# A change to a kernel

A Trainium2 kernel in raw Bass. Each change is traced through the code before it is run; then its result is given, and at the end why.

## The inputs

From the reference program:

~~~python
D_MODEL = 1024
BATCH = 1
SEQ = 128
DEPTH = 2
DEC_BATCH = 1
DEC_SEQ = 256
PAST_LEN = 128
GRID_W = 64
N_HEADS = 8
N_KV_HEADS = 2
HEAD_DIM = 64
GQA_GROUP = N_HEADS // N_KV_HEADS
AXIS_ROPE_DIM = HEAD_DIM // 2
ROPE_THETA = 10000.0
Q_BLOCK = 128
ATT_Q = N_HEADS * HEAD_DIM
ATT_KV = N_KV_HEADS * HEAD_DIM
CONV_CH = 512
CONV_K = 31
FOURIER_GROUPS = 4
FOURIER_GROUP_CH = 128
FOURIER_CH = FOURIER_GROUPS * FOURIER_GROUP_CH
SGU_GROUPS = 4
SGU_GROUP_CH = 128
SGU_CH = SGU_GROUPS * SGU_GROUP_CH
CHUNK = 128
FFN_DIM = 2816
N_SUBLAYERS = 3
N_MOD = 3 * N_SUBLAYERS
EVEN_IN = ATT_Q + 2 * ATT_KV + 2 * CONV_CH
EVEN_OUT = ATT_Q + CONV_CH
ODD_IN = FOURIER_CH + 2 * SGU_CH
ODD_OUT = FOURIER_CH + SGU_CH
N_EVEN = (DEPTH + 1) // 2
N_ODD = DEPTH // 2
RMS_EPS = 1e-6
LN_EPS = 1e-5
kernel_name = 'hybrid_diffusion_prefix_trunk_step'
_drawn_inputs = setup_inputs
def setup_inputs(seed: int = 0) -> dict:
    key = jax.random.key(seed)
    ks = jax.random.split(key, 25)
    def nrm(k, shape, s):
        return jax.random.normal(k, shape, jnp.float32) * s
    return {
        'x_prompt': nrm(ks[0], (BATCH, SEQ, D_MODEL), 1.0),
        'x_sample': nrm(ks[1], (DEC_BATCH, DEC_SEQ, D_MODEL), 1.0),
        'cache_k': nrm(ks[2], (DEC_BATCH, N_EVEN, PAST_LEN, N_KV_HEADS, HEAD_DIM), 1.0),
        'cache_v': nrm(ks[3], (DEC_BATCH, N_EVEN, PAST_LEN, N_KV_HEADS, HEAD_DIM), 1.0),
        'c': nrm(ks[4], (DEC_BATCH, D_MODEL), 1.0),
        'c_ctx': nrm(ks[5], (D_MODEL,), 1.0),
        'w_mod': nrm(ks[6], (DEPTH, D_MODEL, N_MOD * D_MODEL), 0.3 * D_MODEL ** -0.5),
        'b_mod': nrm(ks[7], (DEPTH, N_MOD * D_MODEL), 0.01),
        'norm_g': 1.0 + nrm(ks[8], (DEPTH, N_SUBLAYERS, D_MODEL), 0.05),
        'ffn_w_in': nrm(ks[9], (DEPTH, 2, D_MODEL, 2 * FFN_DIM), D_MODEL ** -0.5),
        'ffn_w_out': nrm(ks[10], (DEPTH, 2, FFN_DIM, D_MODEL), FFN_DIM ** -0.5),
        'ev_w_in': nrm(ks[11], (N_EVEN, D_MODEL, EVEN_IN), D_MODEL ** -0.5),
        'ev_w_out': nrm(ks[12], (N_EVEN, EVEN_OUT, D_MODEL), EVEN_OUT ** -0.5),
        'q_norm_g': 1.0 + nrm(ks[13], (N_EVEN, HEAD_DIM), 0.05),
        'k_norm_g': 1.0 + nrm(ks[14], (N_EVEN, HEAD_DIM), 0.05),
        'conv_w': nrm(ks[15], (N_EVEN, CONV_K, CONV_CH), CONV_K ** -0.5),
        'conv_b': nrm(ks[16], (N_EVEN, CONV_CH), 0.01),
        'conv_norm_g': 1.0 + nrm(ks[17], (N_EVEN, CONV_CH), 0.05),
        'conv_norm_b': nrm(ks[18], (N_EVEN, CONV_CH), 0.01),
        'od_w_in': nrm(ks[19], (N_ODD, D_MODEL, ODD_IN), D_MODEL ** -0.5),
        'od_w_out': nrm(ks[20], (N_ODD, ODD_OUT, D_MODEL), ODD_OUT ** -0.5),
        'sgu_norm_g': 1.0 + nrm(ks[21], (N_ODD, SGU_CH), 0.05),
        'sgu_norm_b': nrm(ks[22], (N_ODD, SGU_CH), 0.01),
        'sgu_w': nrm(ks[23], (N_ODD, SGU_GROUPS, CHUNK, CHUNK), CHUNK ** -0.5),
        'sgu_b': 1.0 + nrm(ks[24], (N_ODD, SGU_GROUPS, CHUNK), 0.01),
    }
def setup_inputs(seed=0):
    import zlib
    import numpy as np
    out = dict(_drawn_inputs(seed))
    spreads = {}
    factors = {'cache_k': 8.0,
     'cache_v': 8.0,
     'b_mod': 3.836,
     'q_norm_g': 8.0,
     'conv_b': 8.0,
     'conv_norm_g': 8.0,
     'conv_norm_b': 8.0,
     'sgu_norm_g': 8.0,
     'sgu_norm_b': 8.0,
     'sgu_b': 8.0}
    for name, (base, spread) in spreads.items():
        noise = np.random.default_rng([zlib.crc32(name.encode()), seed]).standard_normal(out[name].shape)
        drawn = base * np.exp(spread * noise) if base else spread * noise
        out[name] = __import__('jax').numpy.asarray(drawn.astype(out[name].dtype))
    for name, factor in factors.items():
        out[name] = (out[name] * factor).astype(out[name].dtype)
    return out
~~~

## The kernel

This version passes the check below. Parts that the changes do not touch are left out, as marked.

~~~python
from contextlib import ExitStack
import numpy as np
import concourse.bass as bass
import concourse.mybir as mybir
FP32 = mybir.dt.float32
F32R = mybir.dt.float32r
ALU = mybir.AluOpType
ACT = mybir.ActivationFunctionType
AX = mybir.AxisListType
P = 128
D_MODEL, CTX, LAT, PAST = 1024, 128, 256, 128
TOK = CTX + LAT
TT = TOK // P
SEGS = [(0, 0, CTX), (1, CTX, TOK)]
KT = D_MODEL // P
FFN = 2816
FT = FFN // P
HEADS, KV_HEADS, HD = 8, 2, 64
QT = HEADS * HD // P
GRID_W, THETA = 64, 10000.0
CONV_CH, CONV_K = 512, 31
CT = CONV_CH // P
PADW = CONV_K // 2
PAD_AT = [PADW, 2 * PADW + CTX]
PAD_N = 3 * PADW + TOK
CONV_N = PAD_N - (CONV_K - 1)
CONV_AT = [0, CTX + PADW]
N_MOD = 9
N_SUB = 6
MODT = N_MOD * KT
RMS_EPS, LN_EPS = 1e-6, 1e-5
EARLY_TAPS = 3
POOL_TILES, TAP_BUFS = [0, 3], 2
DVE_TILES = [1, 2]
RING = 4
MRING = 3
TRING = 3
STEP_TILES = [1, 2, 1, 2]
UNIT = 2048
HALF = UNIT // 2
FFN_OUT_UNITS = FT // 2
FFN_UNITS = FT + FFN_OUT_UNITS
M0_UNITS, M1_UNITS = 11, 10
_sizes = [FFN_UNITS, M0_UNITS, FFN_UNITS, FFN_UNITS, M1_UNITS, FFN_UNITS]
UNIT0 = [sum(_sizes[:i]) for i in range(6)]
UNITS = sum(_sizes)
PAIR = 2 * P
PAIR_TILES = 2
LOOPS = (FT - 2) // RING
FIRST_TILES = KT * PAIR_TILES
MOD_TILES = 2 * MODT - FIRST_TILES
TILES_BEFORE = {0: TRING, 2: 0, 3: 0, 5: 2}
TILE_LOOPS = {0: LOOPS, 2: LOOPS, 3: LOOPS, 5: 1}
TILES_OUT = {0: [2] * 7 + [1, 0, 0], 2: [1, 1] + [0] * 8, 3: [2] * 5 + [0] * 5, 5: [0] * 10}
TILE0, _t = {}, 0
for _s in (0, 2, 3, 5):
    TILE0[_s] = _t
    _t += TILES_BEFORE[_s] + sum(STEP_TILES) * TILE_LOOPS[_s] + sum(TILES_OUT[_s])
assert _t == MOD_TILES and len(STEP_TILES) == RING and sum(STEP_TILES) % TRING == 0
LAYER_PAIRS = MODT // PAIR_TILES
FFN_OF = {0: (0, 0), 2: (0, 1), 3: (1, 0), 5: (1, 1)}
COND_ROWS = 32
A_BMOD, A_NORM_G, A_ROWS = 0, MODT, MODT + N_SUB * KT
B_BMOD, B_CONV_B = 0, MODT
B_CN_G, B_CN_B, B_SN_G, B_SN_B = (B_CONV_B + CT * i for i in range(1, 5))
B_QG = B_CONV_B + 5 * CT
B_KG, B_ROWS = B_QG + 1, B_QG + 2
R_SWAP, R_COS, R_SIN, R_N = 0, P, P + LAT, P + 2 * LAT
F_CH, F_LAT, F_CTX, F_N = 0, 2 * P, 2 * P + 4 * LAT, 2 * P + 4 * LAT + 2 * P
def shape_constants():
    ident = np.eye(P, dtype=np.float32)
# ... lines 72 to 74 left out
    half = HD // 2
# ... lines 76 to 78 left out
    sin = np.repeat(np.sin(ang), 2, axis=1).T * np.tile([-1.0, 1.0], half)[:, None]
    rope = np.concatenate([swap, np.tile(cos, (2, 1)), np.tile(sin, (2, 1))], axis=1)
    def dft(n):
        a = 2 * np.pi * (np.outer(np.arange(n), np.arange(n)) % n) / n
        return np.cos(a), np.sin(a)
# ... lines 84 to 87 left out
    return (ident, np.ascontiguousarray(rope, dtype=np.float32), np.ascontiguousarray(fourier, dtype=np.float32))
def weight_units(ffn_w_in, ffn_w_out, ev_w_in, ev_w_out, od_w_in, od_w_out):
    units = np.empty((UNITS, P, 2, HALF), np.float32)
    def column_tiles(u, w, tiles):
        for h, t in enumerate(tiles):
            units[u, :, h] = w[:, t * P:(t + 1) * P].reshape(KT, P, P).transpose(1, 0, 2).reshape(P, HALF)
    def out_block(u, w, kt0, d0):
        for h in range(2):
            block = w[(kt0 + 2 * h) * P:(kt0 + 2 * h + 2) * P, d0 * P:(d0 + 4) * P]
            units[u, :, h] = block.reshape(2, P, 4 * P).transpose(1, 0, 2).reshape(P, HALF)
# ... lines 98 to 105 left out
    tiles = [(a0, a0 + CT), (a0 + 1, a0 + CT + 1), (4, 5), (0, 1), (2, 3), (a0 + 2, a0 + CT + 2), (a0 + 3, a0 + CT + 3)]
# ... lines 107 to 115 left out
def modulation_pairs(w_mod):
    w = w_mod[0, :, 0:2 * D_MODEL].reshape(KT, P, 2, KT, P).transpose(3, 1, 0, 2, 4)
    return np.ascontiguousarray(w, dtype=np.float32).reshape(KT, P, UNIT)
def columns(*vectors):
    return np.ascontiguousarray(np.concatenate([np.asarray(v, np.float32).reshape(-1, P) for v in vectors]).T)
def modulation_rows(w_mod):
    w = w_mod.transpose(0, 2, 1).reshape(2 * MODT, P, D_MODEL)[FIRST_TILES:]
    return np.ascontiguousarray(w, dtype=np.float32)
def build(nc, cache_k, cache_v, c, c_ctx, sgu_w, sgu_b, k_ident, k_rope, k_fourier, w_units, w_pairs, w_rows,
          x_cols, cond_cols, cols_a, cols_b, conv_cols, y_cols, new_cache_k, new_cache_v):
    ctx = ExitStack()
    with ctx:
        def sb(name, shape, dt=FP32, stack=ctx):
            return stack.enter_context(nc.sbuf_tensor(name, shape, dt))
        def sem(name):
            return ctx.enter_context(nc.semaphore(name))
# ... lines 132 to 134 left out
        w_lo = sb("w_lo", [P, RING, UNIT], F32R)
        w_hi = sb("w_hi", [P, RING, UNIT], F32R)
        m_raw = sb("m_raw", [P, MRING, UNIT])
        x = sb("x", [P, KT, TOK])
        a_hi = sb("a_hi", [P, KT, TOK], F32R)
        a_lo = sb("a_lo", [P, KT, TOK], F32R)
        ident = sb("ident", [P, P])
        ones = sb("ones", [P, P])
# ... lines 143 to 164 left out
        n_sq = sb("n_sq", [P, KT, TOK], stack=r)
        n_diag = sb("n_diag", [P, TT, P], stack=r)
        n_acc = sb("n_acc", [P, TOK], stack=r)
# ... lines 168 to 207 left out
        ps = ctx.enter_context(nc.psum_tensor("ps", [P, 8, 512], FP32))
        raw_in = [sem(f"raw_in{i}") for i in range(RING)]
        hi_done = sem("hi_done")
        lo_done = sem("lo_done")
        unit_done = sem("unit_done")
        pair_in = [sem(f"pair_in{k}") for k in range(KT)]
        mod_used = sem("mod_used")
        tile_in = [sem(f"tile_in{i}") for i in range(TRING)]
        half_used, tile_used = sem("half_used"), sem("tile_used")
        rows_in, silu_rows = sem("rows_in"), sem("silu_rows")
        part_copied = sem("part_copied")
        cols_done = sem("cols_done")
        first_mods = sem("first_mods")
        const_in, cond_in, x_in = sem("const_in"), sem("cond_in"), sem("x_in")
        vectors_in = sem("vectors_in")
        setup = sem("setup")
        pick_ready = sem("pick_ready")
        cond_ready = sem("cond_ready")
        x_ready = sem("x_ready")
        y_done = sem("y_done")
        sq_done, stat_done, ms_done, root_done, diag_done, bc_done = (
            sem(n) for n in ("sq_done", "stat_done", "ms_done", "root_done", "diag_done", "bc_done"))
        full_done, a_hi_done, a_ready = sem("full_done"), sem("a_hi_done"), sem("a_ready")
# ... lines 231 to 256 left out
        def slot(u):
            return u % RING
        def probs(m):
            return e_sig if m % 2 else prob
        def conv_sum():
            return rot[:].rearrange("p a b -> p (a b)")[:, 0:CONV_N]
        def mod_rows(b):
            return m_raw[:, b // 2, b % 2 * D_MODEL:(b % 2 + 1) * D_MODEL]
        def cond_row(cnd):
            return mod_rows(TRING + cnd)
        def row_products():
            return mod_rows(TRING + 2)
        def first_pair(k):
            return m_raw[:, k, :] if k < MRING else p_raw[:, k - MRING, :]
        @block.sync
        def _(sp):
            def load_unit(u, i=0):
                sp.wait_ge(unit_done, u + 1 + RING * i)
                sp.dma_start(w_raw[:, slot(u), :].unsqueeze(1),
                             w_units[bass.ds(u + i * RING, 1)].rearrange("u p n -> p u n")).then_inc(raw_in[slot(u)], 16)
            def load_pair(k):
                sp.dma_start(first_pair(k), w_pairs[k]).then_inc(pair_in[k], 16)
            def load_tile(n, i=0):
                if n >= TRING:
                    sp.wait_ge(tile_used, n - TRING + 1 + sum(STEP_TILES) * i)
                sp.dma_start(mod_rows(n % TRING).unsqueeze(1),
                             w_rows[bass.ds(n + sum(STEP_TILES) * i, 1)].rearrange("t p n -> p t n")
                             ).then_inc(tile_in[n % TRING], 16)
            def load_ffn(s):
                u0, n = UNIT0[s], TILE0[s]
                if s == 0:
                    load_pair(0)
                    load_unit(u0)
                    load_unit(u0 + 1)
                    for k in range(1, KT):
                        load_pair(k)
                    load_unit(u0 + 2)
                    for dst, src in ((vec_b[:], cols_b), (conv_wt[:], conv_cols)):
                        sp.dma_start(dst, src).then_inc(vectors_in, 16)
                    sp.wait_ge(mod_used, MRING)
                    for cnd, src in enumerate((c_ctx.unsqueeze(0), c)):
                        sp.dma_start(cond_row(cnd), src.to_broadcast([P, D_MODEL])).then_inc(rows_in, 16)
                else:
                    load_unit(u0)
                    load_unit(u0 + 1)
                    load_unit(u0 + 2)
                for _ in range(TILES_BEFORE[s]):
                    load_tile(n)
                    n += 1
                done = 0
                for rounds, with_tiles in ((TILE_LOOPS[s], True), (LOOPS - TILE_LOOPS[s], False)):
                    if rounds:
                        with sp.Fori(0, rounds) as i:
                            for b in range(RING):
                                load_unit(u0 + 3 + RING * done + b, i)
                                if with_tiles:
                                    for t in range(STEP_TILES[b]):
                                        load_tile(n + sum(STEP_TILES[:b]) + t, i)
                        done += rounds
                n += sum(STEP_TILES) * TILE_LOOPS[s]
                for j, tiles in enumerate(TILES_OUT[s]):
                    load_unit(u0 + FT + 1 + j)
                    for _ in range(tiles):
                        load_tile(n)
                        n += 1
            sp.dma_start(cond_raw[:], cond_cols).then_inc(cond_in, 16)
            sp.dma_start(ident[:], k_ident).then_inc(const_in, 16)
            sp.dma_start(vec_a[:], cols_a).then_inc(vectors_in, 16)
            sp.dma_start(x[:], x_cols).then_inc(x_in, 16)
            load_ffn(0)
            u = UNIT0[1]
            for n in range(5):
                load_unit(u + n)
            sp.wait_ge(a_ready, 2 * KT)
            sp.wait_ge(unit_done, RING + UNIT0[1])
            for dst, src in ((rope[:], k_rope), (ck_nat[:], cache_k[0, 0].rearrange("t g d -> t (g d)")),
                             (v_nat[:, TT, :], cache_v[0, 0].rearrange("t g d -> t (g d)"))):
                sp.dma_start(dst, src).then_inc(e_in, 16)
            for n in range(5, M0_UNITS):
                load_unit(u + n)
# ... lines 337 to 339 left out
            for j in range(M1_UNITS):
                load_unit(u + j)
                if j == 3:
                    sp.wait_ge(a_ready, 5 * KT)
                    sp.wait_ge(unit_done, RING + u)
                    for dst, src in ((fourier[:], k_fourier), (ws_nat[:], sgu_w[0].rearrange("g p q -> p g q"))):
                        sp.dma_start(dst, src).then_inc(o_in, 16)
                    for g in range(CT):
                        sp.dma_start(bs[:, g, :], sgu_b[0, g:g + 1, :].to_broadcast([P, P])).then_inc(o_in, 16)
            load_ffn(5)
            for d in range(KT):
                sp.wait_ge(x_ready, KT * N_SUB + d + 1)
                sp.dma_start(y_cols[:, d, :], x[:, d, :]).then_inc(out_done, 16)
            sp.wait_ge(out_done, 16 * KT)
            sp.wait_ge(cache_out, 32)
        @block.gpsimd
        def _(pool):
            nc.gpsimd.memset(cond[:], 0.0).then_inc(setup, 1)
            nc.gpsimd.memset(ones[:], 1.0).then_inc(setup, 1)
            nc.gpsimd.memset(ones_mean[:], 1.0 / CONV_CH).then_inc(setup, 1)
            def add_squares(n):
                for d in range(1, ADDED):
                    pool.wait_ge(sq_done, KT * n + d + 1)
                    if n > 1 or d > 1:
                        pool.wait_ge(acc_done, (ADDED - 1) * (n - 1) + d - 1)
                    first = n_sq[:, 0, :] if d == 1 else n_acc[:]
                    nc.gpsimd.tensor_tensor(n_acc[:], first, n_sq[:, d, :], ALU.add).then_inc(acc_done, 1)
# ... lines 367 to 384 left out
            def add_channel_squares(m, sq):
                for j in range(1, CT):
                    pool.wait_ge(ln_sq, CT * m + j + 1)
                    if m or j > 1:
                        pool.wait_ge(ln_added, (CT - 1) * m + j - 1)
                    nc.gpsimd.tensor_tensor(sq[:, 0, :], sq[:, 0, :], sq[:, j, :], ALU.add).then_inc(ln_added, 1)
# ... lines 391 to 406 left out
        def _(act):
# ... lines 408 to 413 left out
            def split(u, i=0):
                act.wait_ge(raw_in[slot(u)], 16 * (u // RING + 1) + 16 * i)
                act.wait_ge(unit_done, u + 1 + RING * i)
                nc.scalar.activation(w_hi[:, slot(u), :], w_raw[:, slot(u), :], ACT.Copy).then_inc(hi_done, 1)
            def preload(n, func):
                nc.scalar.activation(warm[:, n:n + 1], ones[:, 0:1], func)
            def norm_stats(n):
                preload(n, ACT.Sqrt)
                for d in range(KT):
                    act.wait_ge(x_ready, KT * n + d + 1)
                    nc.scalar.activation(n_sq[:, d, :], x[:, d, :], ACT.Square).then_inc(sq_done, 1)
                act.wait_ge(ms_done, n + 1)
                nc.scalar.activation(stat[:, 4:4 + TT], stat[:, 0:TT], ACT.Sqrt).then_inc(root_done, 1)
            def norm(n, d0=0, d1=KT):
                for d in range(d0, d1):
                    for cnd, lo, hi in SEGS:
                        act.wait_ge(full_done, 2 * (KT * n + d) + cnd + 1)
                        nc.scalar.activation(a_hi[:, d, lo:hi], n_full[:, d, lo:hi], ACT.Identity,
                                             bias=m_shift[:, n, d, cnd:cnd + 1]).then_inc(a_hi_done, 1)
            def ffn(s):
                u0, f = UNIT0[s], FFN_AT[s]
                def step(t, b, i):
                    if u0 + t:
                        split(u0 + t + 2, i)
                    act.wait_ge(unit_done, RING + u0 + t + 1 + RING * i)
                    act.wait_ge(h_ready, FT * f + t + 1 + RING * i)
                    nc.scalar.activation(glu[:, 0, :], ps[:, 2 * b, 0:TOK], ACT.Silu).then_inc(silu_done, 1)
                    act.wait_ge(prod_done, RING + FT * f + t + 1 + RING * i)
                    nc.scalar.activation(h_hi[:, bass.ds(t + RING * i, 1), :], glu[:],
                                         ACT.Copy).then_inc(h_hi_done, 1)
                step(0, 0, 0)
                step(1, 1, 0)
                with act.Fori(0, LOOPS) as i:
                    for b in range(RING):
                        step(2 + b, (2 + b) % RING, i)
                split(u0 + FT + 2)
                ahead = min(FFN_UNITS - FT - 2, UNITS - (u0 + FT + 3))
                with act.Fori(0, ahead // RING) as i:
                    for b in range(RING):
                        split(u0 + FT + 3 + b, i)
                for b in range(ahead // RING * RING, ahead):
                    split(u0 + FT + 3 + b)
                if s < 5:
                    split(u0 + FFN_UNITS + 1)
            norm_stats(0)
            split(0)
            norm(0, 0, 1)
            split(1)
            norm(0, 1, KT)
            split(2)
            act.wait_ge(rows_in, 32)
            for cnd in range(2):
                nc.scalar.activation(cond_row(cnd), cond_row(cnd), ACT.Silu).then_inc(silu_rows, 1)
            ffn(0)
            norm_stats(1)
            norm(1)
            u = UNIT0[1]
            def sigmoid(n, j):
                act.wait_ge(unit_done, RING + u + n + 1)
                if j >= 2:
                    act.wait_ge(glu_done, j - 1)
                nc.scalar.activation(e_sig[:, j % 2, :], ps[:, GLU_BANK[j] + 1, 0:TOK], ACT.Sigmoid).then_inc(sig_done, 1)
# ... lines 476 to 494 left out
            for n in range(2, 5):
                split(u + n + 2)
                tap_products(0, 6 * n - 8, 6 * n - 2)
                act.wait_ge(unit_done, RING + u + n + 1)
                for h in range(2):
                    m = 2 * (n - 2) + h
# ... lines 501 to 527 left out
            def mix_high(j):
                nc.scalar.activation(a_hi[:, j, :], ps[:, j % 2, 0:TOK], ACT.Copy).then_inc(mix_hi, 1)
# ... lines 530 to 563 left out
            def layer_norm_root(m, src):
                for j in range(CT):
                    act.wait_ge(ln_xc, CT * m + j + 1)
                    nc.scalar.activation(qk_sq[:, j, :] if m == 0 else o_sq[:, j, :], src[:, j, :],
                                         ACT.Square).then_inc(ln_sq, 1)
                act.wait_ge(ln_ms, m + 1)
                nc.scalar.activation(stat_row[:, 0:TT], stat[:, 0:TT], ACT.Sqrt).then_inc(ln_root, 1)
# ... lines 571 to 624 left out
            for g in range(CT):
                act.wait_ge(o_bias, g + 1)
                nc.scalar.activation(a_hi[:, CT + g, :], o_sq[:, g, :], ACT.Copy).then_inc(mix_hi, 1)
            split(u + 9)
            split(u + 10)
# ... lines 630 to 634 left out
        def _(dve):
            self_n = [0]
            def mark(ins):
                ins.then_inc(dve_self, 1)
                self_n[0] += 1
                return self_n[0]
            def split(u, i=0):
                dve.wait_ge(hi_done, u + 1 + RING * i)
                nc.vector.tensor_tensor(w_lo[:, slot(u), :], w_raw[:, slot(u), :], w_hi[:, slot(u), :].bitcast(FP32),
                                        ALU.subtract).then_inc(lo_done, 1)
            def part_copy(k):
                dve.wait_ge(mod_used, k + 1)
                if k >= 2:
                    dve.wait_ge(cols_done, k - 1)
                nc.vector.tensor_copy(mod_part[:, k % 2, :], ps[:, SUM_BANK[k % 2], 0:PAIR]).then_inc(part_copied, 1)
            def first_modulation(k):
                dve.wait_ge(cols_done, k + 1)
                nc.vector.tensor_scalar(m_shift[:, 0, k, :], ps[:, 7, 0:2], vec_a[:, A_BMOD + k:A_BMOD + k + 1], None, ALU.add)
                nc.vector.tensor_scalar(m_scale[:, 0, k, :], ps[:, 7, 2:4], scale_bias[:, k:k + 1],
                                        vec_a[:, A_NORM_G + k:A_NORM_G + k + 1], ALU.add, ALU.mult).then_inc(first_mods, 1)
            def mod_tile(n, i=0):
                step = sum(STEP_TILES)
                dve.wait_ge(tile_in[n % TRING], 16 * (n // TRING + 1) + 16 * (step // TRING) * i)
                if n:
                    dve.wait_ge(half_used, n + step * i)
                for cnd, out, done in ((0, row_products(), half_used), (1, mod_rows(n % TRING), tile_used)):
                    nc.vector.scalar_tensor_tensor(
                        out, mod_rows(n % TRING), 1.0, cond_row(cnd), ALU.mult, ALU.mult,
                        accum_out=mod_cols[:, bass.ds(FIRST_TILES + n + step * i, 1), cnd]).then_inc(done, 1)
            def mod_ready(tiles):
                dve.wait_ge(tile_used, tiles - FIRST_TILES)
            def bias(s, which):
                layer, m = s // 3, 3 * (s % 3) + which
                v, base = (vec_a, A_BMOD) if layer == 0 else (vec_b, B_BMOD)
                return v[:, base + m * KT:base + (m + 1) * KT].unsqueeze(2).to_broadcast([P, KT, 2])
            def raw_mod(s, which):
                t = (s // 3) * MODT + (3 * (s % 3) + which) * KT
                return mod_cols[:, t:t + KT, :]
            def modulation_in(s):
                mod_ready((3 * s + 2) * KT)
                mark(nc.vector.tensor_tensor(m_shift[:, s], raw_mod(s, 0), bias(s, 0), ALU.add))
                dve.wait_ge(dve_self, mark(nc.vector.tensor_tensor(m_scale[:, s], raw_mod(s, 1), bias(s, 1), ALU.add)))
                g = vec_a[:, A_NORM_G + s * KT:A_NORM_G + (s + 1) * KT].unsqueeze(2).to_broadcast([P, KT, 2])
                dve.wait_ge(dve_self, mark(nc.vector.scalar_tensor_tensor(
                    m_scale[:, s], m_scale[:, s], 1.0, g, ALU.add, ALU.mult)))
            def modulation_gate(s):
                mod_ready(3 * (s + 1) * KT)
                n = mark(nc.vector.tensor_tensor(m_gate[:, s], raw_mod(s, 2), bias(s, 2), ALU.add))
                dve.wait_ge(dve_self, n)
                if s % 3 != 1:
                    dve.wait_ge(dve_self, mark(nc.vector.tensor_scalar(m_gate[:, s], m_gate[:, s], 0.5, None, ALU.mult)))
            def residual(s, d):
                for cnd, lo, hi in SEGS:
                    ins = nc.vector.scalar_tensor_tensor(x[:, d, lo:hi], ps[:, d, lo:hi], m_gate[:, s, d, cnd:cnd + 1],
                                                         x[:, d, lo:hi], ALU.mult, ALU.add)
                ins.then_inc(x_ready, 1)
            def norm_stats(n):
                dve.wait_ge(stat_done, n + 1)
                nc.vector.tensor_scalar(stat[:, 0:TT], ps[:, 0, 0:TT], 1.0 / D_MODEL, RMS_EPS,
                                        ALU.mult, ALU.add).then_inc(ms_done, 1)
                dve.wait_ge(root_done, n + 1)
                dve.wait_ge(dve_self, mark(nc.vector.reciprocal(stat[:, 8:8 + TT], stat[:, 4:4 + TT])))
                nc.vector.tensor_tensor(n_diag[:], ident[:].unsqueeze(1).to_broadcast([P, TT, P]),
                                        stat[:, 8:8 + TT].unsqueeze(2).to_broadcast([P, TT, P]), ALU.mult).then_inc(diag_done, 1)
            def scaled(n, d):
                for cnd, lo, hi in SEGS:
                    nc.vector.scalar_tensor_tensor(n_full[:, d, lo:hi], ps[:, BC_BANK[n], lo:hi],
                                                   m_scale[:, n, d, cnd:cnd + 1], x[:, d, lo:hi],
                                                   ALU.mult, ALU.mult).then_inc(full_done, 1)
            def low(n, d):
                for cnd, lo, hi in SEGS:
                    dve.wait_ge(a_hi_done, 2 * (KT * n + d) + cnd + 1)
                    ins = nc.vector.scalar_tensor_tensor(a_lo[:, d, lo:hi], n_full[:, d, lo:hi],
                                                         m_shift[:, n, d, cnd:cnd + 1],
                                                         a_hi[:, d, lo:hi].bitcast(FP32), ALU.add, ALU.subtract)
                ins.then_inc(a_ready, 1)
            def norm(n):
                dve.wait_ge(bc_done, n + 1)
                for d in range(KT + 1):
                    if d < KT:
                        scaled(n, d)
                    if d >= 1:
                        low(n, d - 1)
            def ffn(s):
                u0, f, n = UNIT0[s], FFN_AT[s], TILE0[s]
                def step(t, b, i, tiles):
                    if u0 + t:
                        split(u0 + t + 2, i)
                    dve.wait_ge(silu_done, FT * f + t + 1 + RING * i)
                    nc.vector.tensor_tensor(glu[:, 0, :], glu[:, 0, :], ps[:, 2 * b + 1, 0:TOK],
                                            ALU.mult).then_inc(prod_done, 1)
                    dve.wait_ge(h_hi_done, FT * f + t + 1 + RING * i)
                    nc.vector.tensor_tensor(h_lo[:, bass.ds(t + RING * i, 1), :], glu[:],
                                            h_hi[:, bass.ds(t + RING * i, 1), :].bitcast(FP32),
                                            ALU.subtract).then_inc(h_ready, 1)
                    for tile in tiles:
                        mod_tile(tile, i)
                step(0, 0, 0, [])
                if s == 0:
                    dve.wait_ge(silu_rows, 2)
                step(1, 1, 0, range(n, n + TILES_BEFORE[s]))
                n += TILES_BEFORE[s]
                done = 0
                for rounds, with_tiles in ((TILE_LOOPS[s], True), (LOOPS - TILE_LOOPS[s], False)):
                    if rounds:
                        with dve.Fori(0, rounds) as i:
                            for b in range(RING):
                                at = n + sum(STEP_TILES[:b])
                                step(2 + RING * done + b, (2 + b) % RING, i, range(at, at + STEP_TILES[b] * with_tiles))
                        done += rounds
                n += sum(STEP_TILES) * TILE_LOOPS[s]
                for j, tiles in enumerate(TILES_OUT[s]):
                    if u0 + FT + 2 + j < UNITS:
                        split(u0 + FT + 2 + j)
                    for _ in range(tiles):
                        mod_tile(n)
                        n += 1
                if s < 5:
                    split(u0 + FFN_UNITS + 1)
                modulation_gate(s)
                if s < 5:
                    modulation_in(s + 1)
                for d in range(KT):
                    if d < KT - 1:
                        dve.wait_ge(y_done, (KT - 1) * f + M_Y[s] + d + 1)
                    else:
                        dve.wait_ge(unit_done, RING + u0 + FFN_UNITS)
                    residual(s, d)
            dve.sem_inc(lo_done, RING)
            dve.sem_inc(prod_done, RING)
            dve.sem_inc(h_ready, 1)
            dve.wait_ge(const_in, 16)
            nc.vector.tensor_reduce(mod_pick[:], ident[:].rearrange("p (a b) -> p b a", a=4)[:, 0:2, :], axis=AX.X,
                                    op=ALU.add).then_inc(pick_ready, 1)
            dve.wait_ge(x_in, 16)
            dve.sem_inc(x_ready, KT)
            dve.wait_ge(vectors_in, 16)
            dve.wait_ge(dve_self, mark(nc.vector.tensor_scalar(
                scale_bias[:], vec_a[:, A_BMOD + KT:A_BMOD + 2 * KT], 1.0, None, ALU.add)))
            part_copy(0)
            first_modulation(0)
            norm_stats(0)
            split(0)
            dve.wait_ge(bc_done, 1)
            dve.wait_ge(first_mods, 1)
            scaled(0, 0)
            low(0, 0)
            part_copy(1)
            first_modulation(1)
            split(1)
            for k in range(1, KT):
                dve.wait_ge(first_mods, k + 1)
                scaled(0, k)
                if k + 1 < KT:
                    part_copy(k + 1)
                low(0, k)
                if k + 1 < KT:
                    first_modulation(k + 1)
            split(2)
            dve.wait_ge(vectors_in, 48)
# ... lines 795 to 812 left out
            def glu_mul(j):
                dve.wait_ge(sig_done, j + 1)
                dve.wait_ge(e_zero, 1)
                for sgm, lo, hi in SEGS:
                    ins = nc.vector.tensor_tensor(padded[:, j, PAD_AT[sgm]:PAD_AT[sgm] + hi - lo],
                                                  e_sig[:, j % 2, lo:hi], ps[:, GLU_BANK[j], lo:hi], ALU.mult)
                ins.then_inc(glu_done, 1)
# ... lines 820 to 831 left out
            NS = 2 * TT * (QT + 1)
# ... lines 833 to 861 left out
            def attention(m):
                width = CTX if m % TT == 0 else LAT + PAST
                at = slice(2 * m, 2 * m + 2)
                bank = SCORE_BANK[m % 2]
                dve.wait_ge(score_done, m + 1)
                a = mark(nc.vector.tensor_reduce(smax[:, at], ps[:, bank:bank + 2, 0:width], axis=AX.X, op=ALU.max))
                dve.wait_ge(dve_self, a)
                nc.vector.tensor_scalar(smaxn[:, at], smax[:, at], -(HD ** -0.5), None, ALU.mult).then_inc(max_done, 1)
            def normalize(m):
                width = CTX if m % TT == 0 else LAT + PAST
                dve.wait_ge(exp_done, m + 1)
                dve.wait_ge(dve_self, mark(nc.vector.reciprocal(srec[:, 2 * m:2 * m + 2], ssum[:, 2 * m:2 * m + 2])))
                for h in range(2):
                    buf = probs(m)[:, h, 0:width]
                    ins = nc.vector.tensor_scalar(buf, buf, srec[:, 2 * m + h:2 * m + h + 1], None, ALU.mult)
                ins.then_inc(prob_done, 1)
            def mix_low(j, src):
                dve.wait_ge(mix_hi, j + 1)
                nc.vector.tensor_tensor(a_lo[:, j, :], src, a_hi[:, j, :].bitcast(FP32), ALU.subtract).then_inc(mix_ready, 1)
# ... lines 881 to 902 left out
            def layer_norm(m, src, dst, sq, at):
                dve.wait_ge(ln_mean_done, m + 1)
                for j in range(CT):
                    for sgm, lo, hi in SEGS:
                        ins = nc.vector.tensor_tensor(dst[:, j, lo:hi], src[:, j, at[sgm]:at[sgm] + hi - lo],
                                                      ps[:, 4, lo:hi], ALU.subtract)
                    ins.then_inc(ln_xc, 1)
            def layer_norm_scale(m, bank, diag):
                dve.wait_ge(ln_stat, m + 1)
                nc.vector.tensor_scalar(stat[:, 0:TT], ps[:, bank, 0:TT], 1.0 / CONV_CH, LN_EPS, ALU.mult, ALU.add).then_inc(ln_ms, 1)
                dve.wait_ge(ln_root, m + 1)
                dve.wait_ge(dve_self, mark(nc.vector.reciprocal(stat[:, 8:8 + TT], stat_row[:, 0:TT])))
                for tt in range(TT):
                    ins = nc.vector.tensor_scalar(diag[:, tt, :], ident[:], stat[:, 8 + tt:9 + tt], None, ALU.mult)
                ins.then_inc(ln_diag, 1)
# ... lines 918 to 995 left out
        def _(pe):
            mm = nc.tensor.matmul
            def three(out, whi, wlo, mhi, mlo, start, stop):
                mm(out, whi, mhi, start=start, stop=False)
                mm(out, whi, mlo, start=False, stop=False)
                return mm(out, wlo, mhi, start=False, stop=stop)
            def tile_of(w, u, n):
                return w[:, slot(u), n * P:(n + 1) * P]
            def in_unit(u, banks, i=0):
                pe.wait_ge(lo_done, RING + u + 1 + RING * i)
                for k in range(KT):
                    for h in range(2):
                        ins = three(ps[:, banks + h, 0:TOK], tile_of(w_hi, u, h * KT + k), tile_of(w_lo, u, h * KT + k),
                                    a_hi[:, k, :], a_lo[:, k, :], k == 0, k == KT - 1)
                ins.then_inc(unit_done, 1)
            def first_units(u, banks, n, together=True):
# ... lines 1012 to 1024 left out
                for k in range(KT):
                    pe.wait_ge(a_ready, KT * n + k + 1)
                    for m in range(2):
# ... lines 1028 to 1030 left out
                        if k == KT - 1:
                            ins.then_inc(unit_done, 1)
            def mod_sums(k):
                pe.wait_ge(pair_in[k], 16)
                if k >= 2:
                    pe.wait_ge(part_copied, k - 1)
                for t in range(KT):
                    j = t % 4
                    ins = mm(ps[32 * j:32 * j + 32, SUM_BANK[k % 2], 0:PAIR], cond[:, t, :],
                             first_pair(k)[:, t * PAIR:(t + 1) * PAIR], start=t < 4, stop=t >= 4)
                ins.then_inc(mod_used, 1)
            def mod_columns(k):
                pe.wait_ge(part_copied, k + 1)
                if k:
                    pe.wait_ge(first_mods, k)
                for q in range(PAIR_TILES):
                    ins = mm(ps[:, 7, 2 * q:2 * q + 2], mod_part[:, k % 2, q * P:(q + 1) * P], mod_pick[:], start=True, stop=True)
                ins.then_inc(cols_done, 1)
            def token_sums(out, src, k, last):
                for tt in range(TT):
                    ins = mm(out[:, tt:tt + 1], src[:, tt * P:(tt + 1) * P], ones[:, 0:1], start=(k == 0 and tt == 0),
                             stop=last, skip_group_check=True)
                return ins
            def spread(bank, diag):
                for tt in range(TT):
                    ins = mm(ps[:, bank, tt * P:(tt + 1) * P], ones[:], diag[:, tt, :], start=True, stop=True)
                return ins
            def norm_sums(n):
                for d in range(ADDED, KT):
                    pe.wait_ge(sq_done, KT * n + d + 1)
                    token_sums(ps[:, 0, :], n_sq[:, d, :], d - ADDED, False)
                pe.wait_ge(acc_done, (ADDED - 1) * n)
                token_sums(ps[:, 0, :], n_acc[:], 1, True).then_inc(stat_done, 1)
            def norm_spread(n):
                pe.wait_ge(diag_done, n + 1)
                spread(BC_BANK[n], n_diag).then_inc(bc_done, 1)
            def norm(n):
                norm_sums(n)
                norm_spread(n)
            def ffn(s):
                u0, f = UNIT0[s], FFN_AT[s]
                def step(t, i):
                    pe.wait_ge(prod_done, FT * f + t + 1 + RING * i)
                    in_unit(u0 + t, 2 * (t % RING), i)
                if s:
                    first_units(u0, (0, 2), s)
                with pe.Fori(0, LOOPS) as i:
                    for b in range(RING):
                        step(2 + b, i)
                def out_unit(u, t, i, first=False):
                    pe.wait_ge(lo_done, RING + u + 1 + RING * i)
                    for h in range(2):
                        fm = bass.ds(2 * t + h + 2 * RING * i, 1)
                        mhi, mlo = h_hi[:, fm, :], h_lo[:, fm, :]
                        for d in (4, 5, 6, 7, 0, 1, 2, 3) if first else range(KT):
                            if first and h == 0 and d % 2 == 0:
                                pe.wait_ge(prod_done, RING + FT * f + FT - {4: 3, 6: 2, 0: 1, 2: 0}[d])
                            ins = three(ps[:, d:d + 1, 0:TOK], tile_of(w_hi, u, h * KT + d), tile_of(w_lo, u, h * KT + d),
                                        mhi, mlo, first and h == 0, False)
                    ins.then_inc(unit_done, 1)
                pe.wait_ge(h_ready, 1 + FT * f + 2)
                out_unit(u0 + FT, 0, 0, True)
                pe.wait_ge(h_ready, 1 + FT * (f + 1))
                rounds = (FFN_OUT_UNITS - 2) // RING
                with pe.Fori(0, rounds) as i:
                    for b in range(RING):
                        out_unit(u0 + FT + 1 + b, 1 + b, i)
                for t in range(1 + RING * rounds, FFN_OUT_UNITS - 1):
                    out_unit(u0 + FT + t, t, 0)
                u = u0 + FFN_UNITS - 1
                pe.wait_ge(lo_done, RING + u + 1)
                for d in range(KT):
                    for h in range(2):
                        ft = FT - 2 + h
                        ins = three(ps[:, d, 0:TOK], tile_of(w_hi, u, h * KT + d), tile_of(w_lo, u, h * KT + d),
                                    h_hi[:, ft, :], h_lo[:, ft, :], False, h == 1)
                    ins.then_inc(y_done if d < KT - 1 else unit_done, 1)
            def proj_out(u, kt0, d0, last, ready, beside=None):
                pe.wait_ge(lo_done, RING + u + 1)
                for d in range(4):
                    for k in range(4):
# ... lines 1112 to 1114 left out
                        ins = three(ps[:, d0 + d, 0:TOK], tile_of(w_hi, u, at), tile_of(w_lo, u, at),
                                    a_hi[:, kt0 + k, :], a_lo[:, kt0 + k, :], not last and k == 0, last and k == 3)
                    if last:
                        ins.then_inc(y_done if d < 3 else unit_done, 1)
                    if d == 2 and beside is not None:
                        beside()
                if not last:
                    ins.then_inc(unit_done, 1)
            pe.sem_inc(unit_done, RING)
            pe.wait_ge(cond_ready, 2)
            mod_sums(0)
            pe.wait_ge(pick_ready, 1)
            mod_columns(0)
            for d in range(KT):
                pe.wait_ge(sq_done, d + 1)
                ins = token_sums(ps[:, 0, :], n_sq[:, d, :], d, d == KT - 1)
            ins.then_inc(stat_done, 1)
            norm_spread(0)
            mod_sums(1)
            mod_columns(1)
            for k in range(KT):
                if k + 2 < KT:
                    mod_sums(k + 2)
                pe.wait_ge(a_ready, k + 1)
                for m in range(2):
                    if k == 0:
                        pe.wait_ge(lo_done, RING + m + 1)
                    for h in range(2):
                        ins = three(ps[:, 2 * m + h, 0:TOK], tile_of(w_hi, m, h * KT + k), tile_of(w_lo, m, h * KT + k),
                                    a_hi[:, k, :], a_lo[:, k, :], k == 0, k == KT - 1)
                    if k == KT - 1:
                        ins.then_inc(unit_done, 1)
                if k + 2 < KT:
                    mod_columns(k + 2)
            ffn(0)
            norm(1)
            u = UNIT0[1]
            first_units(u, GLU_BANK, 1, False)
            in_unit(u + 2, QKV_BANK[2])
            in_unit(u + 3, QKV_BANK[3])
            def qk_sums(j):
                pe.wait_ge(qk_sq_done, (j + 1) % (QT + 1) + 1)
                for tt in range(TT):
                    n = 2 * (TT * j + tt)
                    ins = mm(ps[:, 6, n:n + 2], qk_sq[:, j, tt * P:(tt + 1) * P], pick_half[:], start=True, stop=True)
                return ins
# ... lines 1161 to 1197 left out
            def scores(m):
                j, tt = m // TT, m % TT
                keys = slice(0, CTX) if tt == 0 else slice(CTX, TOK + PAST)
                if m >= 2:
                    pe.wait_ge(exp_done, m - 1)
                for h in range(2):
                    o = h * HD
                    ins = mm(ps[:, SCORE_BANK[m % 2] + h, 0:keys.stop - keys.start], qk[o:o + HD, j, tt * P:(tt + 1) * P],
                             kdup[o:o + HD, j // 2, keys], start=True, stop=True)
                ins.then_inc(score_done, 1)
            def flip(m):
                pe.wait_ge(prob_done, m + 1)
                if m == 0:
                    pe.wait_ge(glu_done, CT)
                for h in range(2):
                    if m:
                        pe.wait_ge(pt_copied, 2 * m + h - 1)
                    for k in range(1 if m % TT == 0 else 3):
                        ins = nc.tensor.transpose(ps[:, 6 + h, k * P:(k + 1) * P], probs(m)[:, h, k * P:(k + 1) * P], ident[:])
                    ins.then_inc(pt_done, 1)
# ... lines 1218 to 1238 left out
            def means(src, at):
                for sgm, lo, hi in SEGS:
                    ins = mm(ps[:, 4, lo:hi], ones_mean[:], src[:, at[sgm]:at[sgm] + hi - lo], start=True, stop=True)
                ins.then_inc(ln_mean_done, 1)
            def variances(m, sq, bank):
                pe.wait_ge(ln_added, (CT - 1) * (m + 1))
                token_sums(ps[:, bank, :], sq[:, 0, :], 0, True).then_inc(ln_stat, 1)
# ... lines 1246 to 1250 left out
            def spread_beside():
                pe.wait_ge(ln_diag, 1)
                for tt in range(TT):
                    ins = mm(ps[:, 4 + tt, TOK:], ones[:], e_diag[:, tt, :], start=False, stop=False, skip_group_check=True)
                ins.then_inc(ln_bc, 1)
# ... lines 1256 to 1323 left out
FFN_AT = {0: 0, 2: 1, 3: 2, 5: 3}
M_Y = {0: 0, 2: 6, 3: 6, 5: 12}
O_BANK = [0, 2, 6, 0, 2, 6]
O_ZBANK = [0, 1, 2, 3, 5, 0]
O_VBANK = [7, 1, 2]
GLU_BANK = [0, 6, 4, 6]
QKV_BANK = {2: 2, 3: 4, 4: 0}
BC_BANKS = [0, 1, 2, 3, 7]
SWAP_BANKS = [(0, 2, 2), (2, 4, 0), (4, 5, 1)]
ADDED = KT - 2
SCORE_BANK = [4, 2]
PAIR_STEPS = QT * TT
SUM_BANK = [6, 4]
BC_BANK = [5, 5, 7, 7, 7, 7]
_INS = ["cache_k", "cache_v", "c", "c_ctx", "sgu_w", "sgu_b"]
_VECTORS = ["b_mod", "norm_g", "conv_b", "conv_norm_g", "conv_norm_b", "sgu_norm_g", "sgu_norm_b", "q_norm_g", "k_norm_g"]
_PROJECTIONS = ["ffn_w_in", "ffn_w_out", "ev_w_in", "ev_w_out", "od_w_in", "od_w_out"]
_OUTS = [(P, KT, TOK), (1, 1, CTX, KV_HEADS, HD), (1, 1, CTX, KV_HEADS, HD)]
def kernel(**inputs):
    import concourse.bacc as bacc
# ... lines 1344 to 1355 left out
    named["cols_b"] = columns(vectors["b_mod"][1], *(vectors[n] for n in _VECTORS[2:7]),
                              *(np.tile(vectors[n], 2) for n in _VECTORS[7:]))
    named["conv_cols"] = np.ascontiguousarray(np.asarray(inputs["conv_w"])[0].reshape(CONV_K, CT, P).transpose(2, 1, 0))
    arrays, args = {}, []
    for name, a in named.items():
        arrays[f"in_{name}"] = a
        args.append(nc.dram_tensor(f"in_{name}", a.shape, mybir.dt.from_np(a.dtype), kind="ExternalInput").ap())
    for i, shape in enumerate(_OUTS):
        args.append(nc.dram_tensor(f"out_{i}", shape, FP32, kind="ExternalOutput").ap())
# ... lines 1365 to 1370 left out
~~~

## The check

Each version is built for the chip and then run in the instruction-level simulator with its race detector on. The run must end, and the outputs must be finite and agree with the reference within bounds. A version can fail by a data race, a semaphore race, a deadlock, NaN or inf, wrong values, a read of memory that it has not written, or a refusal by the build. The simulator fills memory that was never written with NaN and refuses most reads of bytes that still belong to an earlier tile. The race detector takes semaphore waits and drains, with what follows from them, as order. Queue order serves between TensorE's matmuls and transposes, except in the row-tile case below; on another engine it does not order a compute instruction's write after an earlier compute instruction's read, whatever the distance. It also counts as data races, when nothing orders them, two engines on one PSUM bank and 32-partition quadrant, reads included; two matmuls from different row tiles of one tiling mode into one bank and quadrant; and two Pool instructions in which different Q7 cores both read or both write the same 16 partitions, the cores being counted from each operand's start partition. A wait on an engine's compute instruction covers its earlier compute instructions. Most reads of SBUF or PSUM bytes last written under another tensor's name are refused, padding included.

## Change 1, to the kernel above

~~~diff
--- before.py
+++ after.py
@@ -33,8 +33,8 @@
 POOL_TILES, TAP_BUFS = [0, 3], 2
 DVE_TILES = [1, 2]
 RING = 4
-MRING = 3
-TRING = 3
+MRING = 5
+TRING = 6
 STEP_TILES = [1, 2, 1, 2]
 UNIT = 2048
 HALF = UNIT // 2
@@ -49,7 +49,7 @@
 LOOPS = (FT - 2) // RING
 FIRST_TILES = KT * PAIR_TILES
 MOD_TILES = 2 * MODT - FIRST_TILES
-TILES_BEFORE = {0: TRING, 2: 0, 3: 0, 5: 2}
+TILES_BEFORE = {0: 3, 2: 0, 3: 0, 5: 2}
 TILE_LOOPS = {0: LOOPS, 2: LOOPS, 3: LOOPS, 5: 1}
 TILES_OUT = {0: [2] * 7 + [1, 0, 0], 2: [1, 1] + [0] * 8, 3: [2] * 5 + [0] * 5, 5: [0] * 10}
 TILE0, _t = {}, 0
@@ -218,7 +218,9 @@
         part_copied = sem("part_copied")
         cols_done = sem("cols_done")
         first_mods = sem("first_mods")
-        const_in, cond_in, x_in = sem("const_in"), sem("cond_in"), sem("x_in")
+        first_sums = sem("first_sums")
+        const_in, cond_in = sem("const_in"), sem("cond_in")
+        x_in = [sem(f"x_in{h}") for h in range(2)]
         vectors_in = sem("vectors_in")
         setup = sem("setup")
         pick_ready = sem("pick_ready")
@@ -277,18 +279,18 @@
             def load_pair(k):
                 sp.dma_start(first_pair(k), w_pairs[k]).then_inc(pair_in[k], 16)
             def load_tile(n, i=0):
-                if n >= TRING:
-                    sp.wait_ge(tile_used, n - TRING + 1 + sum(STEP_TILES) * i)
+                sp.wait_ge(tile_used, n + 1 + sum(STEP_TILES) * i)
                 sp.dma_start(mod_rows(n % TRING).unsqueeze(1),
                              w_rows[bass.ds(n + sum(STEP_TILES) * i, 1)].rearrange("t p n -> p t n")
                              ).then_inc(tile_in[n % TRING], 16)
             def load_ffn(s):
                 u0, n = UNIT0[s], TILE0[s]
                 if s == 0:
+                    load_unit(u0)
                     load_pair(0)
-                    load_unit(u0)
+                    load_pair(1)
                     load_unit(u0 + 1)
-                    for k in range(1, KT):
+                    for k in range(2, KT):
                         load_pair(k)
                     load_unit(u0 + 2)
                     for dst, src in ((vec_b[:], cols_b), (conv_wt[:], conv_cols)):
@@ -322,7 +324,9 @@
             sp.dma_start(cond_raw[:], cond_cols).then_inc(cond_in, 16)
             sp.dma_start(ident[:], k_ident).then_inc(const_in, 16)
             sp.dma_start(vec_a[:], cols_a).then_inc(vectors_in, 16)
-            sp.dma_start(x[:], x_cols).then_inc(x_in, 16)
+            for h in range(2):
+                half = slice(h * KT // 2, (h + 1) * KT // 2)
+                sp.dma_start(x[:, half, :], x_cols[:, half, :]).then_inc(x_in[h], 16)
             load_ffn(0)
             u = UNIT0[1]
             for n in range(5):
@@ -457,9 +461,9 @@
                     split(u0 + FFN_UNITS + 1)
             norm_stats(0)
             split(0)
-            norm(0, 0, 1)
+            norm(0, 0, 2)
             split(1)
-            norm(0, 1, KT)
+            norm(0, 2, KT)
             split(2)
             act.wait_ge(rows_in, 32)
             for cnd in range(2):
@@ -662,7 +666,7 @@
                         out, mod_rows(n % TRING), 1.0, cond_row(cnd), ALU.mult, ALU.mult,
                         accum_out=mod_cols[:, bass.ds(FIRST_TILES + n + step * i, 1), cnd]).then_inc(done, 1)
             def mod_ready(tiles):
-                dve.wait_ge(tile_used, tiles - FIRST_TILES)
+                dve.wait_ge(tile_used, TRING + tiles - FIRST_TILES)
             def bias(s, which):
                 layer, m = s // 3, 3 * (s % 3) + which
                 v, base = (vec_a, A_BMOD) if layer == 0 else (vec_b, B_BMOD)
@@ -761,28 +765,41 @@
                         dve.wait_ge(unit_done, RING + u0 + FFN_UNITS)
                     residual(s, d)
             dve.sem_inc(lo_done, RING)
+            dve.sem_inc(tile_used, TRING)
             dve.sem_inc(prod_done, RING)
             dve.sem_inc(h_ready, 1)
             dve.wait_ge(const_in, 16)
             nc.vector.tensor_reduce(mod_pick[:], ident[:].rearrange("p (a b) -> p b a", a=4)[:, 0:2, :], axis=AX.X,
                                     op=ALU.add).then_inc(pick_ready, 1)
-            dve.wait_ge(x_in, 16)
-            dve.sem_inc(x_ready, KT)
+            for h in range(2):
+                dve.wait_ge(x_in[h], 16)
+                dve.sem_inc(x_ready, KT // 2)
             dve.wait_ge(vectors_in, 16)
             dve.wait_ge(dve_self, mark(nc.vector.tensor_scalar(
                 scale_bias[:], vec_a[:, A_BMOD + KT:A_BMOD + 2 * KT], 1.0, None, ALU.add)))
+            for d in range(1, KT):
+                dve.wait_ge(sq_done, d + 1)
+                if d > 1:
+                    dve.wait_ge(first_sums, d - 1)
+                nc.vector.tensor_tensor(n_acc[:], n_sq[:, 0, :] if d == 1 else n_acc[:], n_sq[:, d, :],
+                                        ALU.add).then_inc(first_sums, 1)
+            norm_stats(0)
             part_copy(0)
+            split(0)
             first_modulation(0)
-            norm_stats(0)
-            split(0)
+            part_copy(1)
             dve.wait_ge(bc_done, 1)
             dve.wait_ge(first_mods, 1)
             scaled(0, 0)
             low(0, 0)
-            part_copy(1)
             first_modulation(1)
+            dve.wait_ge(first_mods, 2)
+            scaled(0, 1)
+            low(0, 1)
+            part_copy(2)
             split(1)
-            for k in range(1, KT):
+            first_modulation(2)
+            for k in range(2, KT):
                 dve.wait_ge(first_mods, k + 1)
                 scaled(0, k)
                 if k + 1 < KT:
@@ -1059,14 +1076,20 @@
                 for d in range(ADDED, KT):
                     pe.wait_ge(sq_done, KT * n + d + 1)
                     token_sums(ps[:, 0, :], n_sq[:, d, :], d - ADDED, False)
+                keep_busy(2)
                 pe.wait_ge(acc_done, (ADDED - 1) * n)
                 token_sums(ps[:, 0, :], n_acc[:], 1, True).then_inc(stat_done, 1)
             def norm_spread(n):
                 pe.wait_ge(diag_done, n + 1)
                 spread(BC_BANK[n], n_diag).then_inc(bc_done, 1)
+            def keep_busy(n):
+                for _ in range(n):
+                    mm(ps[:, IDLE_BANK, 0:P], ones[:], ident[:], start=True, stop=True)
             def norm(n):
                 norm_sums(n)
+                keep_busy(BUSY_SUMS)
                 norm_spread(n)
+                keep_busy(BUSY_SPREAD)
             def ffn(s):
                 u0, f = UNIT0[s], FFN_AT[s]
                 def step(t, i):
@@ -1121,31 +1144,37 @@
                 if not last:
                     ins.then_inc(unit_done, 1)
             pe.sem_inc(unit_done, RING)
+            pe.wait_ge(setup, 3)
+            pe.wait_ge(const_in, 16)
+            keep_busy(BUSY_OPENING)
+            pe.wait_ge(first_sums, KT - 1)
+            token_sums(ps[:, 0, :], n_acc[:], 0, True).then_inc(stat_done, 1)
+            keep_busy(BUSY_SUMS)
+            norm_spread(0)
             pe.wait_ge(cond_ready, 2)
             mod_sums(0)
             pe.wait_ge(pick_ready, 1)
             mod_columns(0)
-            for d in range(KT):
-                pe.wait_ge(sq_done, d + 1)
-                ins = token_sums(ps[:, 0, :], n_sq[:, d, :], d, d == KT - 1)
-            ins.then_inc(stat_done, 1)
-            norm_spread(0)
             mod_sums(1)
             mod_columns(1)
+            def first_tile(m, k):
+                if k == 0:
+                    pe.wait_ge(lo_done, RING + m + 1)
+                for h in range(2):
+                    ins = three(ps[:, 2 * m + h, 0:TOK], tile_of(w_hi, m, h * KT + k), tile_of(w_lo, m, h * KT + k),
+                                a_hi[:, k, :], a_lo[:, k, :], k == 0, k == KT - 1)
+                if k == KT - 1:
+                    ins.then_inc(unit_done, 1)
             for k in range(KT):
                 if k + 2 < KT:
                     mod_sums(k + 2)
                 pe.wait_ge(a_ready, k + 1)
-                for m in range(2):
-                    if k == 0:
-                        pe.wait_ge(lo_done, RING + m + 1)
-                    for h in range(2):
-                        ins = three(ps[:, 2 * m + h, 0:TOK], tile_of(w_hi, m, h * KT + k), tile_of(w_lo, m, h * KT + k),
-                                    a_hi[:, k, :], a_lo[:, k, :], k == 0, k == KT - 1)
-                    if k == KT - 1:
-                        ins.then_inc(unit_done, 1)
+                first_tile(0, k)
+                if k:
+                    first_tile(1, k - 1)
                 if k + 2 < KT:
                     mod_columns(k + 2)
+            first_tile(1, KT - 1)
             ffn(0)
             norm(1)
             u = UNIT0[1]
@@ -1331,6 +1360,8 @@
 BC_BANKS = [0, 1, 2, 3, 7]
 SWAP_BANKS = [(0, 2, 2), (2, 4, 0), (4, 5, 1)]
 ADDED = KT - 2
+BUSY_OPENING = 22
+IDLE_BANK, BUSY_SUMS, BUSY_SPREAD = 1, 5, 8
 SCORE_BANK = [4, 2]
 PAIR_STEPS = QT * TT
 SUM_BANK = [6, 4]
~~~

### Trace

1. Hunks in order.
   - MRING goes 3→5 and TRING 3→6, which touches `m_raw`, `first_pair`, `mod_rows`, `cond_row`, `row_products` and the `tile_in` list.
   - `TILES_BEFORE[0]` becomes a literal 3.
   - `first_sums` is new, and `x_in` becomes two semaphores.
   - `load_tile` always waits on `tile_used`, now offset by TRING.
   - Load order: unit 0, pair 0, pair 1, unit 1, then the rest.
   - x arrives in two halves.
   - ACT norm 0 is cut at d=2.
   - `mod_ready` gains TRING.
   - The DVE opening is reordered. It sums squares into `n_acc`.
   - PE gains `keep_busy` on bank 1, a reordered opening and a skewed `first_tile`.
   - New constants are added.

2. Tile arithmetic. LOOPS is 20//4=5, and MOD_TILES is 144-16=128. The stages give 3+30+15=48, 0+30+2=32, 0+30+10=40 and 2+6+0=8, in all 128. 6%6=0, so the assertion holds.

3. Do the rows of `m_raw` collide? Tiles use rows 0..5, which is `m_raw` 0..2. The condition rows are 6 and 7, which is `m_raw` 3. `row_products` is row 8, the first half of `m_raw` 4. All are inside five slots. Pairs 0..4 occupied those slots. `sp.wait_ge(mod_used, MRING)` now waits for 5, so `mod_sums(4)` has read its pair before SP issues condition rows or tiles. DVE writes row 8 only after `tile_in` and `silu_rows`, which follow from that wait. Pairs 5..7 go to `p_raw` 0..2.

4. Can the wait for mod_used 5 hang? `mod_sums(4)` sits at PE loop k=2. It needs pair 4, `part_copied` 3 and the earlier work on units 0 and 1. Those loads are all issued before the wait.

5. Tile ring. DVE seeds `tile_used` with 6. Tile 0 waits for 1 and tile 5 for 6, both at once. Tile 6 waits for 7, which is tile 0 finished. In the loop, static tile 3 at i=1 is tile 9: it waits for 10, so tiles 0..3 are finished, and slot 3 is free. DVE waits `tile_in[3]` for 16+16*1=32, its second load. In stage 5, tile 122 has slot 2 and needs 16*(20+1). The last tile, 127, waits for 128, which is 6+122, so tile 121, the former holder of slot 1, is done. `mod_ready` for `modulation_in(1)` wants 6+40-16=30, tile 23 finished, and stage 0 consumes 48. The counts close.

6. Does the enlarged ring fit? `m_raw` gains 2*8 KiB=16 KiB. The allocations of `w_raw`, `p_raw`, `h_hi`, `h_lo` and the phase stacks are left out, so no total can be formed. This remains the unresolved part.

7. x halves. Each `x_in[h]` has one DMA and one wait for 16. `x_ready` reaches 4 and then 8. ACT's square d waits for d+1, so d=3 needs only the first half and d=4 the second. Hidden uses of `x_in` cannot be judged.

8. Sum of squares. DVE at d=1 waits for sq_done 2 and writes `n_acc` from slices 0 and 1. At d=2 it waits for sq_done 3 and first_sums 1, which orders the read of `n_acc`. At d=7 it waits for 8 and 6. PE waits for first_sums 7, equal to `KT - 1`. `token_sums(..., 0, True)` starts only at tt=0; columns 1 and 2 then find clear bits and overwrite, as the Trainium skill's PSUM page describes. The result is the complete sum. `n_acc` is next written by Pool in norm 1, behind sq_done 10, which depends on the residuals of stage 0 and therefore on these reads.

9. Opening order on PE, DVE and ACT. PE issues sums. DVE `norm_stats(0)` receives stat_done 1, ACT gives root_done 1 and DVE gives diag_done 1. PE spreads into bank 5, then runs `mod_sums(0)` into bank 6, and `mod_columns(0)` waits for part_copied 1. DVE now runs `part_copy(0)`, which meets it. `split(0)` needs ACT's hi_done 1, which comes after ACT's norm statistics. `first_modulation(0)` gets cols_done 1, and `part_copy(1)` gets mod_used 2. PE's `mod_columns(1)` gets part_copied 2 and first_mods 1. DVE's `low(0,0)` needs a_hi_done 2, the first part of ACT's `norm(0,0,2)`.

10. Is there a cycle at d=1? DVE's `first_modulation(1)` gets cols_done 2 and raises first_mods to 2. `scaled(0,1)` and `low(0,1)` pair with ACT d=1, which now precedes ACT `split(1)`. `part_copy(2)` needs mod_used 3. PE's k=0 issues `mod_sums(2)` before waiting for a_ready, so it arrives. DVE `split(1)` waits for hi_done 2, which ACT gives after d=1. `first_modulation(2)` needs cols_done 3. PE's k=0 requires a_ready 1 and lo_done 5 only, then part_copied 3 and first_mods 2. The old requirement for unit 1 at k=0 is gone, and each wait that remains there is met, which closes the cycle question.

11. PE middle and last trips. At k=1, `mod_sums(3)` needs part_copied 2, the tile of unit 1 needs lo_done 6 from `split(1)`, and `mod_columns(3)` needs part_copied 4. DVE k=2 runs `part_copy(3)` before `low(0,2)`, with mod_used 4 already issued. Inductively, DVE trip k supplies what PE trip k-1 needs. At k=7 unit 0 ends and unit_done is 5. `first_tile(1, 7)` follows and makes it 6. Unit 1 thus sees k=0..7, with start at 0 and stop at 7.

12. PSUM reuse in the opening. Unit 0 uses banks 0 and 1, unit 1 uses 2 and 3. Bank 0 was read by DVE before diag_done, which PE waited for. Later FFN writes to banks 4..7 follow a_ready 8. On DVE that follows `part_copy(7)`, `first_modulation(7)` and every `scaled`, so those reads are covered.

13. Does `keep_busy` disturb bank 1? `IDLE_BANK` is 1, the destination is [128,128] fp32, and the operands are `ones` and `ident`. PE waits for setup 3, matching the three printed Pool increments, and const_in 16 for `ident`. A hidden increment of `setup` cannot be excluded. In `norm_sums(n)` the fillers come after sq_done 8n+8. That requires x_ready 8n+8, so all residual reads of banks 0..7 are finished, bank 1 included. Their start flag clears bank 1's bits only, while bank 0's open group stays. The 5 and 8 later fillers precede the next PE writes in queue order, which serves between TensorE's matmuls except in the row-tile case, not met here.

14. Does some engine read bank 1 beside later fillers? DVE reads bank 0 in `norm_stats` and bank 5 or 7 in `scaled`; ACT reads SBUF. Sublayer outputs in bank 1 are read behind later PE increments. `first_units` and the even and odd middles are partly left out, but each printed input group begins with start at k=0.

15. Names. `keep_busy` is bound before `norm_sums` is called. The constants are module-level, defined before `kernel` runs. No new operand breaks an engine or memory rule.

16. Weighing. No printed ordering, count or bank fault was found. The riskiest new access is the filler write to bank 1 in `norm_sums`, closed by `pe.wait_ge(sq_done, KT * n + d + 1)` at d=7. The residual risk is the 16 KiB growth against unseen allocations, then hidden users of the changed semaphores. The forecast is a pass.

Verdict before the run: it passes the check (chance of passing: 84 in 100).

### Result

The version passed the check. It also gave the right result on a Trainium2 chip.

## Why change 1 passed

A near version failed with a data race:

~~~text
RaceCondition: Single-core race (core 0)
WRITE(m_raw) without proper synchronization with prior op WRITE(m_raw) that updates tile_in3 to 16, but this WRITE only waited on tile_in3 >= 0. Both are SDMA packets (numbered per (queue, engine) ring, over the whole run, in the order their producers registered them): prior is packets on HWDGE queue of SP (qSPDynamicHW) engines 0,1,2,3,4,5,6,7,8,9,10,11,12,13,14,15 (#24 on engine 0); current is packets on HWDGE queue of SP (qSPDynamicHW) engines 0,1,2,3,4,5,6,7,8,9,10,11,12,13,14,15 (#34 on engine 0): same ring (engine 0), but no packet from #24 up to (not including) #34 carries DMB or WB, an [cut]
[cut]
~~~

From that version to this one:

~~~diff
--- before.py
+++ after.py
@@ -280,6 +280,5 @@
                 sp.dma_start(first_pair(k), w_pairs[k]).then_inc(pair_in[k], 16)
             def load_tile(n, i=0):
-                if n >= TRING:
-                    sp.wait_ge(tile_used, n - TRING + 1 + sum(STEP_TILES) * i)
+                sp.wait_ge(tile_used, n + 1 + sum(STEP_TILES) * i)
                 sp.dma_start(mod_rows(n % TRING).unsqueeze(1),
                              w_rows[bass.ds(n + sum(STEP_TILES) * i, 1)].rearrange("t p n -> p t n")
@@ -668,5 +667,5 @@
                         accum_out=mod_cols[:, bass.ds(FIRST_TILES + n + step * i, 1), cnd]).then_inc(done, 1)
             def mod_ready(tiles):
-                dve.wait_ge(tile_used, tiles - FIRST_TILES)
+                dve.wait_ge(tile_used, TRING + tiles - FIRST_TILES)
             def bias(s, which):
                 layer, m = s // 3, 3 * (s % 3) + which
@@ -767,4 +766,5 @@
                     residual(s, d)
             dve.sem_inc(lo_done, RING)
+            dve.sem_inc(tile_used, TRING)
             dve.sem_inc(prod_done, RING)
             dve.sem_inc(h_ready, 1)
~~~

The place most easily broken is the tile ring inside stage 0's hardware loop. With `TRING` = 6 and `TILES_BEFORE[0]` = 3, the loop's static tiles are 3 to 8, and `i` adds 6 per round.

The near version tested `if n >= TRING` on the static number. Tiles 3, 4 and 5 therefore skipped the wait in every round, not only the first. At i=1, static tile 3 is tile 9, again in slot 3, with nothing holding it behind tile 3's load or its readers. The message names two writes of `m_raw`, the prior one raising `tile_in3` to 16 and the later one having waited only for `>= 0`. The pair is likely tiles 3 and 9. In the original kernel `TRING` was 3 and the loop began at tile 3, so every loop tile passed the test.

Here `sp.wait_ge(tile_used, n + 1 + sum(STEP_TILES) * i)` is unconditional and `dve.sem_inc(tile_used, TRING)` seeds six free slots. Tile 9 waits for 10, which is the seed plus tiles 0 to 3 used. `mod_ready` carries the same offset.

The deciding rule comes from the code and the message. The DMA page agrees that DMAs on one queue are not ordered without a completion wait.

The trace in hindsight. Step 5 decided it: it ran static tile 3 at i=1 as tile 9 and found the wait for 10, which frees slot 3, and it checked the `mod_ready` offset. The result settles step 6's space doubt, left open because allocations are not printed. It also answers, for the check, the doubts about hidden users of `x_in` in step 7, a hidden increment of `setup` in step 13, and the left-out middle sublayers behind steps 13 and 14. The separate chip run gave the right result.

To carry over. When a DMA ring is deepened, check whether a Python guard on the static index, such as `if n >= TRING`, now falls inside a hardware loop, where it removes the wait in every round; if the semaphore is seeded instead, check that each of its waits carries the offset.
